# A change to a kernel

A Trainium2 kernel in raw Bass. Each change is traced through the code before it is run; then its result is given, and at the end why.

## The inputs

From the reference program:

~~~python
D_MODEL = 1024
BATCH = 1
SEQ = 256
DEPTH = 1
DEC_BATCH = 8
DEC_SEQ = 8
PAST_LEN = 2048
PAGE_SIZE = 128
MIX_WIDTH = D_MODEL
LRU_WIDTH = MIX_WIDTH // 2
SGU_WIDTH = MIX_WIDTH - LRU_WIDTH
HEAD_DIM = 64
LRU_HEADS = LRU_WIDTH // HEAD_DIM
SGU_HEADS = SGU_WIDTH // HEAD_DIM
N_OUT_GROUPS = MIX_WIDTH // HEAD_DIM
CHUNK = 128
CONV_WIDTH = 4
LRU_C = 8.0
IN_COLS = 2 * LRU_WIDTH + 2 * SGU_WIDTH
N_EXPERTS = 64
TOP_K = 8
EXPERT_DIM = D_MODEL // 4
SHARED_DIM = D_MODEL // 4
ROUTED_SCALE = 2.5
EPS = 1e-6
kernel_name = 'hymba_style_rglru_sgu_moe_adaln_step'
~~~

The reference program's inputs, by name, type and shape:

~~~text
x_prompt: float32 [1, 256, 1024]
x_sample: float32 [8, 8, 1024]
c_prompt: float32 [1, 1024]
c_sample: float32 [8, 1024]
state_lru_h: float32 [1, 8, 512]
state_conv: float32 [1, 8, 3, 512]
ada_w: float32 [1, 1024, 6144]
ada_b: float32 [1, 6144]
norm_mix_g: float32 [1, 1024]
norm_ffn_g: float32 [1, 1024]
w_in: float32 [1, 1024, 2048]
conv_w: float32 [1, 4, 512]
conv_b: float32 [1, 512]
gate_r_w: float32 [1, 8, 64, 64]
gate_r_b: float32 [1, 512]
gate_i_w: float32 [1, 8, 64, 64]
gate_i_b: float32 [1, 512]
lru_lambda: float32 [1, 512]
sgu_norm_g: float32 [1, 512]
sgu_w: float32 [1, 8, 128, 128]
sgu_b: float32 [1, 8, 128]
out_norm_g: float32 [1, 1024]
w_out: float32 [1, 1024, 1024]
router_w: float32 [1, 1024, 64]
router_bias: float32 [1, 64]
exp_w_gate: float32 [1, 64, 1024, 256]
exp_w_up: float32 [1, 64, 1024, 256]
exp_w_down: float32 [1, 64, 256, 1024]
shared_w_gate: float32 [1, 1024, 256]
shared_w_up: float32 [1, 1024, 256]
shared_w_down: float32 [1, 256, 1024]
final_norm_g: float32 [1024]
~~~

## The kernel

This version passes the check below. Parts that the changes do not touch are left out, as marked.

~~~python
from contextlib import ExitStack
import concourse.bass as bass
from concourse import mybir
F32 = mybir.dt.float32
U32 = mybir.dt.uint32
BF16 = mybir.dt.bfloat16
I32 = mybir.dt.int32
ALU = mybir.AluOpType
ACT = mybir.ActivationFunctionType
AX = mybir.AxisListType.X
P = 128
D = 1024
KT = D // P
NPR = 256
NB, NT = 8, 8
T = NPR + NB * NT
TILES = [(0, 128), (128, 128), (256, 64)]
W = 512
CW = 4
CT = W // P
NE = 64
FE = 256
NSEQ = 9
EPS = 1e-6
HALF = D // 2
OOB = 2 * D
SLOTS = 4
# ... lines 28 to 32 left out
def build(nc, io):
    with ExitStack() as ctx:
# ... lines 35 to 42 left out
        gu = [sb(f"gu{s}", [P, KT, 512]) for s in range(SLOTS)]
        dn = sb("dn", [P, SLOTS, 2 * D])
        x = sb("x", [P, 3, D])
        xn = sb("xn", [P, 3, D])
        xT = sb("xT", [P, KT, T])
        mb = sb("mb", [P, 2, 2, D])
        gmod = sb("gmod", [P, 2, D])
        gn = sb("gn", [P, D])
        sh = sb("sh", [P, 3, D])
        et = sb("et", [P, 7296])
        ident = sb("ident", [P, P])
        ones = sb("ones", [P, P])
# ... lines 55 to 59 left out
        chT = sb("chT", [P, CT, 41])
        small = sb("small", [P, 64])
        wrt = sb("wrt", [P, KT, NE])
# ... lines 63 to 69 left out
        hc = sb("hc", [P, CT, 36])
        dnf = dn[:, :, :].rearrange("p s n -> p (s n)")
        def lru(n):
            return dnf[:, n * 1280:(n + 1) * 1280].rearrange("p (c t) -> p c t", c=CT)
        xc, rr, aa, ii, dd, ga = (lru(n) for n in range(6))
# ... lines 75 to 94 left out
        hrow = shf[:, 2560:3072]
        xnf = xn[:, :, :].rearrange("p t n -> p (t n)")
        us = xnf[:, 0:1536].rearrange("p (t n) -> p t n", t=3)
# ... lines 98 to 103 left out
        up = part(512)
        hid_f = part(512)
        hid = hid_f.rearrange("p (s j f) -> p s j f", s=2, j=2)
# ... lines 107 to 116 stand in the diff
        mbf = mb[:, :, :, :].rearrange("p a b n -> p (a b n)")
        score = mbf[:, 0:192].rearrange("p (t e) -> p t e", t=3)
# ... lines 119 to 121 left out
        pos = mbf[:, 768:960].rearrange("p (t e) -> p t e", t=3)
# ... lines 123 to 126 left out
        rsc = mbf[:, 1408:1420]
# ... lines 128 to 138 stand in the diff
        ld_piece = [sem(f"ld_piece{i}") for i in range(SLOTS)]
        ld_gu = [sem(f"ld_gu{i}") for i in range(SLOTS)]
        ld_dn = [sem(f"ld_dn{i}") for i in range(SLOTS)]
        ld_shared_gu, ld_shared_dn = sem("ld_shared_gu"), sem("ld_shared_dn")
# ... lines 143 to 157 left out
        SH_NO = NP
        E_NO = NP + 1
        SH_SLOT = SH_NO % SLOTS
# ... lines 161 to 171 left out
        def dslot(u):
# ... lines 173 to 191 stand in the diff
        vrs = small[:, 9:12]
        s8 = small[:, 12:16]
# ... lines 194 to 198 left out
        def mb_view(w, g):
            return mb[0:P if w == 0 else 64, :, w, :].rearrange("p a (j g n) -> p a j g n", j=2, g=4)[:, :, :, g, :]
        def gmod_view(w, g):
            return gmod[0:P if w == 0 else 64, w, :].rearrange("p (j g n) -> p j g n", j=2, g=4)[:, :, g, :]
        def bc_view(b, n):
            return bank[b][0:n, :].rearrange("p (a j n) -> p a j n", a=2, j=2)
        block = ctx.enter_context(nc.Block())
        @block.sync
        def _(sync):
# ... lines 208 to 239 left out
            def load_dn(r, i, u):
# ... lines 241 to 245 left out
                sync.dma_start(dn[:, dslot(u), :], ed[i * U + u]).then_inc(ld_dn[dslot(u)], 16)
            def back(i, u):
# ... lines 248 to 254 stand in the diff
                load_dn(0, 0, u)
# ... lines 256 to 283 left out
            for t, (t0, n) in enumerate(TILES):
                sync.wait_ge(s["out_done"], t + 1)
                dst = io["y_prompt"][0, t0:t0 + n, :] if t < 2 else io["y_sample"].rearrange("b t n -> (b t) n")
# ... lines 287 to 291 left out
        def _(pool):
# ... lines 293 to 304 left out
            for g in range(4):
                pool.wait_ge(s["spreads"], 2 * g + 2)
                pool.affine_select(out=spread_p[:, :], in_=spread_p[:, :], compare_op=ALU.not_equal, fill=1.0, base=-32 * g,
                                   pattern=[[0, P]], channel_multiplier=1).then_inc(s["spreads"], 1)
# ... lines 309 to 314 stand in the diff
            pool.wait_ge(s["ld_wsn"], 16 * NB)
# ... lines 316 to 394 left out
        def _(act):
            nl = [0]
            def link(ins):
                nl[0] += 1
                ins.then_inc(act_link, 1)
# ... lines 400 to 410 stand in the diff
            act.wait_ge(s["sumsq_v"], 2)
            for t, (t0, n) in enumerate(TILES):
# ... lines 413 to 418 stand in the diff
            for r0, src in rows:
# ... lines 420 to 432 left out
            for b in range(NB):
# ... lines 434 to 443 stand in the diff
                return prj_bank((kind, n))
            act.wait_ge(s["conv_step"], 1)
# ... lines 446 to 472 left out
            def gelu(kind, dst):
                for t, (t0, n) in enumerate(TILES):
                    b = prj(kind, t)
                    if t < 2:
                        act.activation(dst[:, t, :], b[:, :], ACT.Gelu_apprx_tanh).then_inc(s["prj_evac"], 1)
                    else:
                        act.activation(dst[0:64, 2, 0:FE], b[0:64, 0:FE], ACT.Gelu_apprx_tanh).then_inc(s["gelu_half"], 1)
                        act.activation(dst[0:64, 2, FE:W], b[64:P, 0:FE], ACT.Gelu_apprx_tanh).then_inc(s["prj_evac"], 1)
            gelu("v", vv)
            act.wait_ge(s["gelu_half"], 1)
            for t, (t0, n) in enumerate(TILES):
                act.wait_ge(s["prj_evac"], prj_no[("v", t)] + 1)
                act.activation(us[0:n, t, :], vv[0:n, t, :], ACT.Square, accum_out=vss[0:n, t:t + 1]).then_inc(s["gv_sq"], 1)
            act.wait_ge(s["v_rs"], 4)
# ... lines 487 to 499 stand in the diff
            for t, (t0, n) in enumerate(TILES):
                if t == 2:
                    act.wait_ge(s["wout_ready"], 5)
                    act.activation(wo_hi, bank[WO_BANK[4]][64:P, :], ACT.Copy).then_inc(s["wo_moved"], 1)
                act.wait_ge(s["x2_done"], t + 1)
# ... lines 505 to 533 stand in the diff
            def gates(r, i, u):
                e = r * NE + i * U + u
                act.wait_ge(s["gu_done"], e + 1)
# ... lines 537 to 540 left out
            def y1(r, i, u):
                e = r * NE + i * U + u
                act.wait_ge(s["y_ready"], e + 1)
                act.wait_ge(s["idx_ready"], e + 1)
                if not (isinstance(e, int) and e < 2):
                    act.wait_ge(scattered[1], 16 * e - 16)
                act.activation(yo[:, u % 2, 1, :], bank[6][:, :], ACT.Copy, scale=pick_out[:, u, 1, 1:2]).then_inc(s["y1_evac"], 1)
# ... lines 548 to 553 stand in the diff
                        y1(r, i if u else i - 1, (u - 1) % U)
# ... lines 555 to 573 left out
        def _(pe):
            def tp_wait(n):
                if TP[n] >= 2:
                    pe.wait_ge(s["tp_evac"], TP[n] - 1)
                return tp_bank(n)
# ... lines 579 to 582 left out
            def ada(j):
                w = piece("ada", j)
                if j >= 2:
                    pe.wait_ge(s["mod_evac"], j - 1)
                for k in range(KT):
                    for g in range(4):
                        mm = pe.matmul(bank[j % 2][32 * g:32 * g + 32, 0:P], cT[:, k, :], w[:, k, g * P:(g + 1) * P],
                                       start=(k == 0), stop=(k == KT - 1))
                mm.then_inc(s["mod_ready"], 1)
# ... lines 592 to 596 left out
            def channels(kind, j):
                w = piece("in", j)
                for c in range(CT):
                    b = prj_wait(kind, c)
                    for k in range(KT):
                        mm = pe.matmul(b[:, 0:T], w[:, k, c * P:(c + 1) * P], xT[:, k, :], start=(k == 0), stop=(k == KT - 1))
                    mm.then_inc(s["prj_ready"], 1)
            def tile_product(b, t, w, width, ks=range(KT)):
                t0, n = TILES[t]
                for k in ks:
                    if t < 2:
                        mm = pe.matmul(b[:, 0:width], xT[:, k, t0:t0 + n], w[:, k, :], start=(k == 0), stop=(k == KT - 1))
                    else:
                        for c in range(2):
                            mm = pe.matmul(b[64 * c:64 * c + 64, 0:width // 2], xT[:, k, t0:t0 + n],
                                           w[:, k, c * width // 2:(c + 1) * width // 2], start=(k == 0), stop=(k == KT - 1))
                return mm
            def tokens(kind, j):
                w = piece("in", j)
                for t in range(3):
                    tile_product(prj_wait(kind, t), t, w, W).then_inc(s["prj_ready"], 1)
# ... lines 618 to 624 left out
            b = tp_wait("c")
            for k in range(KT):
# ... lines 627 to 637 stand in the diff
                        mm = pe.transpose(b[:, k * P:k * P + n], xn[0:n, t, (4 * h + k) * P:(4 * h + k + 1) * P], ident[0:n, 0:n])
# ... lines 639 to 660 stand in the diff
                for c in range(CT):
                    pe.matmul(prj_wait(kind, c)[:, 0:T], wt[:, c, :], xc[:, c, :], start=True, stop=True).then_inc(s["prj_ready"], 1)
# ... lines 663 to 673 left out
            for g in range(4):
                b = 4 + prj_no[("gm", g)] % 4
# ... lines 676 to 682 stand in the diff
            ada(9)
# ... lines 684 to 698 stand in the diff
                for g in range(8):
# ... lines 700 to 710 stand in the diff
                    b = bank[WO_BANK[2 * t + c]] if t < 2 else bank[WO_BANK[4]]
                    if t < 2:
                        for k in ks:
                            mm = pe.matmul(b[:, :], xT[:, k, t0:t0 + n], w[c][:, k, :], start=(k == 0), stop=(k == KT - 1))
                        if ks[-1] == KT - 1:
                            mm.then_inc(s["wout_ready"], 1)
                if t == 2:
                    for k in ks:
                        for c in range(2):
                            mm = pe.matmul(b[64 * c:64 * c + 64, :], xT[:, k, t0:t0 + n], w[c][:, k, :], start=(k == 0), stop=(k == KT - 1))
                    if ks[-1] == KT - 1:
                        mm.then_inc(s["wout_ready"], 1)
# ... lines 723 to 752 stand in the diff
            pe.wait_ge(s["mod_evac"], 12)
# ... lines 754 to 769 stand in the diff
# ... lines 770 to 773 left out
            for q in range(3):
# ... lines 775 to 809 stand in the diff
                    for t, (t0, n) in enumerate(TILES):
# ... lines 811 to 832 left out
            def gate_up(r, i, u, full):
                e = r * NE + i * U + u
                pe.wait_ge(ld_gu[gslot(u)], 8 * (e - u % SLOTS) + 32)
# ... lines 836 to 842 stand in the diff
# ... lines 843 to 850 left out
                blocks(0).then_inc(s["gu_done"], 1)
# ... lines 852 to 858 stand in the diff
                        mm = pe.transpose(bank[4][:, (2 * b + j) * 64:(2 * b + j + 1) * 64], hid[0:64, b, j, :], ident[0:64, 0:64])
# ... lines 860 to 863 left out
            def down(r, i, u, full):
# ... lines 865 to 871 stand in the diff
# ... lines 872 to 881 left out
            def body(r, i, first=False, last=False):
                now = is_full(r, i, 0)
# ... lines 884 to 889 stand in the diff
# ... lines 890 to 894 left out
                    if before is not None:
# ... lines 896 to 904 stand in the diff
# ... lines 905 to 915 left out
        def _(dve):
            nl = [0]
            def link(ins):
                nl[0] += 1
                ins.then_inc(dve_link, 1)
                dve.wait_ge(dve_link, nl[0])
            def tp_get(n):
                dve.wait_ge(s["tp_ready"], TP[n] + 1)
                return tp_bank(n)
# ... lines 925 to 948 left out
            dve.reciprocal(rstd, rstd).then_inc(s["rs_in"], 1)
            def mod(j):
# ... lines 951 to 958 stand in the diff
                dve.scalar_tensor_tensor(mb[0:64, 1, 1, :], mb[0:64, 1, 1, :], 1.0, gn[0:64, :], ALU.add, ALU.mult).then_inc(s["mod_scaled"], 1)
            def normed(t, done, work):
                n = TILES[t][1]
                w = t // 2
# ... lines 963 to 990 stand in the diff
# ... lines 991 to 1029 left out
            dve.tensor_copy(hc[:, :, 12:36].rearrange("p c (b j) -> p c b j", b=NB), xas[:, :, :, NT:SS]).then_inc(s["conv_done"], 1)
# ... lines 1031 to 1033 left out
                dve.tensor_copy(wT[:, 4 * h:4 * h + 4, :], tp_get(f"w{h}")[:, :].rearrange("p (g q) -> p g q", g=4)).then_inc(s["tp_evac"], 1)
# ... lines 1035 to 1064 left out
                dve.tensor_scalar(dd[:, c, :], tp_get(f"g{c}")[:, 0:T], EPS, None, ALU.add).then_inc(s["tp_evac"], 1)
# ... lines 1066 to 1080 left out
            link(dve.tensor_tensor(ga, ga, dd, ALU.mult))
# ... lines 1082 to 1090 stand in the diff
                sq = wnat[0:n, 0:4, :].rearrange("p g q -> p (g q)")
                bs = (bsT if t < 2 else bsS)[0:n, :].rearrange("p (g o) -> p g o", o=1).to_broadcast([n, 8, 64])
                st = 7 * t
                uu = us[0:n, t, :]
                dve.tensor_tensor(v3(sq), v3(tp_get(f"s{t}")[0:n, :]), bs, ALU.add).then_inc(s["tp_evac"], 1)
                dve.wait_ge(s["tp_evac"], TP[f"s{t}"] + 1)
                dve.wait_ge(s["prj_evac"], prj_no[("u", t)] + 1)
                dve.tensor_tensor(uu, uu, sq, ALU.mult).then_inc(s["yb_step"], 1)
                dve.wait_ge(s["yb_step"], st + 1)
                dve.tensor_tensor(sq, uu, uu, ALU.mult).then_inc(s["yb_step"], 1)
                dve.wait_ge(s["yb_step"], st + 2)
                gs = small[0:n, 16:24]
                dve.tensor_reduce(gs, v3(sq), AX, ALU.add).then_inc(s["yb_step"], 1)
# ... lines 1104 to 1107 left out
                dve.wait_ge(s["yb_step"], st + 5)
# ... lines 1109 to 1124 stand in the diff
                for c in range(2):
# ... lines 1126 to 1137 left out
            def norm2(t):
# ... lines 1139 to 1146 left out
                normed(t, "xn_ready", work)
# ... lines 1148 to 1162 stand in the diff
                return ap.rearrange("p (t o) -> p t o", o=1).to_broadcast([P, 3, NE])
            dve.wait_ge(s["sc_done"], 3)
            dve.wait_ge(s["ld_router"], 32)
# ... lines 1166 to 1169 left out
            for t in range(3):
# ... lines 1171 to 1177 stand in the diff
            link(dve.reciprocal(rsc[:, 0:3], rsc[:, 0:3]))
# ... lines 1179 to 1195 left out
            link(dve.tensor_copy(cnt_i[:, NE:NE + 1], cmax))
# ... lines 1197 to 1211 stand in the diff
                    dve.wait_ge(s["sel_ready"], e)
                for t, (t0, n) in enumerate(TILES):
                    ins = dve.tensor_scalar(sel[0:n, t, :], iota_s[0:n, :], pos[0:n, t, bass.ds(i * U + u, 1)], None, ALU.is_equal)
# ... lines 1215 to 1224 left out
                dve.tensor_scalar(idx[:, u, :], pick_out[:, u, :, 0], halfc[:, 0:1], None, ALU.add).then_inc(s["idx_ready"], 1)
            def xt0(r, i, u):
                dve.wait_ge(s["xt_ready"], r * NE + i * U + u + 1)
                dve.tensor_copy(xt[:, 0].rearrange("p k h n -> p (k h n)"), bank[2][:, :]).then_inc(s["xt0_evac"], 1)
# ... lines 1229 to 1240 left out
            def y0(r, i, u):
# ... lines 1242 to 1260 left out
            def rounds(r):
# ... lines 1262 to 1269 stand in the diff
                    dve.wait_ge(s["sh_evac"], 6)
# ... lines 1271 to 1312 left out
def kernel(**inputs):
# ... lines 1314 to 1318 left out
    for name in _INS:
        a = np.ascontiguousarray(inputs[name])
        arrays[f"in_{name}"] = a
        io[name] = nc.dram_tensor(f"in_{name}", a.shape, mybir.dt.from_np(a.dtype), kind="ExternalInput").ap()
    for name, shape in _OUTS:
        io[name] = nc.dram_tensor(f"out_{name}", shape, F32, kind="ExternalOutput").ap()
# ... lines 1325 to 1327 left out
~~~

## The check

Each version is built for the chip and then run in the instruction-level simulator with its race detector on. The run must end, and the outputs must be finite and agree with the reference within bounds. A version can fail by a data race, a semaphore race, a deadlock, NaN or inf, wrong values, a read of memory that it has not written, or a refusal by the build. The simulator fills memory that was never written with NaN and refuses most reads of bytes that still belong to an earlier tile.

## Change 1, to the kernel above

~~~diff
--- before.py
+++ after.py
@@ -107,10 +107,11 @@
         hT = part(256).rearrange("p (s j n) -> p s j n", s=2, j=2)
         sel = part(384).bitcast(BF16).rearrange("p (t n) -> p t n", t=3)
         yo = part(2048).rearrange("p (a s n) -> p a s n", a=2, s=2)
+        xs_pre = dnf[0:64, 5120:5120 + D]
         shid = et[:, o[0] - 768:o[0] - 512]
         shT = et[:, o[0] - 512:o[0] - 256].rearrange("p (j n) -> p j n", j=2)
         sgs = et[:, o[0] - 256:o[0]]
-        up_s = up[0:64, 0:FE]
+        up_s = hid_f[0:64, 0:FE]
         wo_hi = hid_f[0:64, :]
         sqy = et[:, 3072:4096]
         assert o[0] <= 7296
@@ -128,11 +129,11 @@
         bank = [ctx.enter_context(nc.psum_tensor(f"bank{b}", [P, 512], F32)) for b in range(8)]
         names = """v_out consts consts_v cT_zero spreads blk_zero ld_c ld_x ld_ch ld_adab ld_gn ld_rg ld_sgu ld_wsn ld_rows ld_router
             acc_zeroed zero_ready csilu tp_ready tp_evac mod_ready mod_evac sumsq sumsq_v rs_in rstd_ready
-            bc_ready bc_evac_v bc_evac_a gm_in ffn_in gf_ready gf_in up_moved wo_moved mod_scaled xn_done xn_ready xn_free prj_ready prj_evac conv_step conv_done softp softp_exp
+            bc_ready bc_evac_v bc_evac_a gm_in ffn_in gf_ready gf_in up_moved wo_moved mod_scaled xn_done xn_done_s xn_ready xn_free prj_ready prj_evac conv_step conv_done softp softp_exp
             gates_done expd lru_den lru_sqrt lru_u lru_h ya_sq gms_eps gms_sqrt ya_done msk gv_sq v_rs v_sqrt v_done
             yb_step yb_sqrt out_small_ready out_small wout_ready x2_done x2_sq rs2_in rs2 sc_done route_step routed
             logit_done mask_done tok_written sh_ready sh_act sh_hid sh_down_ready sh_evac final_gn gf_back
-            xg_zero gelu_half sel_built sel_ready idx_ready gate_ready xt_ready xt0_evac xt1_evac gu_done sg_evac up_evac hid_ready
+            xg_zero h_ready h_evac x_pre pool_step gelu_half sel_built sel_ready idx_ready gate_ready xt_ready xt0_evac xt1_evac gu_done sg_evac up_evac hid_ready
             ht_ready ht_evac y_ready y0_evac y1_evac pool_go pad_set pos_shifted flags
             fin_step pre_done fin_sq fin_rs out_done gn_ffn gn_fin hc_done mix_free vq""".split()
         s = {n: sem(n) for n in names}
@@ -173,19 +174,19 @@
             return (1 + u) % SLOTS
         TP = {}
         for n in (["c"] + [f"x{t}{h}" for t in range(3) for h in range(2)] + ["ch", "w0", "w1", "ws"]
-                  + [f"g{c}" for c in range(CT)] + ["s0", "s1", "s2", "hc"] + ["y0", "y1", "y2"]
-                  + [f"z{t}{h}" for t in range(3) for h in range(2)] + ["logit", "pos"] + ["h0", "h1", "h2"]):
+                  + [f"g{c}" for c in range(CT)] + ["s0", "s1", "s2", "y0", "y1", "y2", "hc"]
+                  + [f"z{t}{h}" for t in range(3) for h in range(2)] + ["pos"]):
             TP[n] = len(TP)
         def tp_bank(n):
             return bank[2 + TP[n] % 2]
         PRJ = ([("xa", c) for c in range(CT)] + [("ga", c) for c in range(CT)] + [("r", c) for c in range(CT)]
                + [("i", c) for c in range(CT)] + [("gm", g) for g in range(4)] + [("v", t) for t in range(3)]
-               + [("u", t) for t in range(3)] + [("fp", g) for g in range(4)] + [("fs", g) for g in range(4)])
+               + [("fp", g) for g in range(4)] + [("fs", g) for g in range(4)] + [("u", t) for t in range(3)])
         prj_no = {n: i for i, n in enumerate(PRJ)}
         def prj_bank(n):
             return bank[4 + prj_no[n] % 4]
         WO_BANK = [4, 5, 6, 7, 0]
-        GF_BANK = [1, 7, 0, 6]
+        GF_BANK = [1, 5, 0, 6]
         rstd = small[:, 0:3]
         ssq = small[:, 3:6]
         vss = small[:, 6:9]
@@ -248,7 +249,7 @@
                 return (i, u - 1) if u else (i - 1, U - 1)
             for u in range(3):
                 load_gu(0, 0, u)
-            sync.wait_ge(s["ya_done"], 4 * CT)
+            sync.wait_ge(s["ya_done"], CT)
             sync.wait_ge(s["mix_free"], 1)
             sync.dma_start(dn[:, 0, :], io["shared_w_down"][0].rearrange("(p j) n -> p (j n)", j=2)).then_inc(ld_shared_dn, 16)
             for u in range(2):
@@ -309,6 +310,15 @@
                 ss = spread_s[:, :].rearrange("p (b t) -> p b t", b=NB)
                 pool.affine_select(out=ss, in_=ss, compare_op=ALU.not_equal, fill=1.0, base=-32 * g - 1,
                                    pattern=[[-1, NB], [0, NT]], channel_multiplier=1).then_inc(s["spreads"], 1)
+            pool.wait_ge(s["x_pre"], 3)
+            pool.wait_ge(s["bc_evac_a"], 4)
+            sc1 = mb[0:64, 1, 1, :]
+            pool.tensor_tensor(sc1, sc1, xs_pre, ALU.mult).then_inc(s["pool_step"], 1)
+            pool.wait_ge(s["pool_step"], 1)
+            pool.tensor_tensor(xs_pre, xs_pre, sc1, ALU.add).then_inc(s["pool_step"], 1)
+            pool.wait_ge(s["pool_step"], 2)
+            pool.tensor_tensor(xn[0:64, 2, :].rearrange("t (k p) -> t p k", k=KT), xs_pre.rearrange("t (p k) -> t p k", k=KT),
+                               mb[0:64, 0, 1, :].rearrange("t (p k) -> t p k", k=KT), ALU.add).then_inc(s["xn_done_s"], 1)
             pool.wait_ge(s["ld_sgu"], 16)
             pool.affine_select(out=wnat, in_=wnat, compare_op=ALU.is_ge, fill=0.0, base=0,
                                pattern=[[0, 8], [-1, P]], channel_multiplier=1).then_inc(s["msk"], 1)
@@ -400,11 +410,11 @@
                 act.wait_ge(act_link, nl[0])
             def bc_evac_act():
                 act.wait_ge(s["bc_ready"], 1)
+                for g in range(4):
+                    act.activation(mb_view(1, g), bc_view(g, 64), ACT.Copy).then_inc(s["bc_evac_a"], 1)
+                act.wait_ge(s["bc_ready"], 2)
                 for g in range(2):
                     act.activation(mb_view(0, g), bc_view(4 + g, P), ACT.Copy).then_inc(s["bc_evac_a"], 1)
-                act.wait_ge(s["bc_ready"], 2)
-                for g in range(2):
-                    act.activation(mb_view(1, g), bc_view(g, 64), ACT.Copy).then_inc(s["bc_evac_a"], 1)
             act.wait_ge(s["ld_c"], 32)
             act.activation(crow, crow, ACT.Silu).then_inc(s["csilu"], 1)
             act.wait_ge(s["ld_x"], 32)
@@ -413,6 +423,15 @@
                 act.activation(xn[0:n, t, :], x[0:n, t, :], ACT.Square, accum_out=ssq[0:n, t:t + 1]).then_inc(s["sumsq"], 1)
             act.wait_ge(s["rs_in"], 4)
             act.activation(rstd, rstd, ACT.Sqrt).then_inc(s["rstd_ready"], 1)
+            def xT_back(name, t):
+                t0, n = TILES[t]
+                for h in range(2):
+                    act.wait_ge(s["tp_ready"], TP[f"{name}{t}{h}"] + 1)
+                    act.activation(xT[:, 4 * h:4 * h + 4, t0:t0 + n],
+                                   tp_bank(f"{name}{t}{h}")[:, :].rearrange("p (k n) -> p k n", k=4)[:, :, 0:n], ACT.Copy).then_inc(s["tp_evac"], 1)
+            bc_evac_act()
+            for t in range(3):
+                xT_back("x", t)
             rows = [(0, io["state_conv"][0].rearrange("b j n -> (b j) n")), (24, io["state_lru_h"][0]), (32, io["conv_w"][0]),
                     (36, io["conv_b"]), (37, io["gate_r_b"]), (38, io["gate_i_b"]), (39, io["lru_lambda"]),
                     (40, io["out_norm_g"][:, 0:W])]
@@ -434,10 +453,9 @@
                 act.dma_start(bsS[8 * b:8 * b + 8, :], io["sgu_b"][0, :, 0:NT].rearrange("g p -> p g")).then_inc(s["ld_rows"], 16)
             act.dma_start(wrt[:, :, :], io["router_w"][0].rearrange("(p k) e -> p k e", k=KT)).then_inc(s["ld_router"], 16)
             act.dma_start(rbias[:, :], io["router_bias"].to_broadcast([P, NE])).then_inc(s["ld_router"], 16)
-            bc_evac_act()
             act.wait_ge(s["softp"], 2)
             act.activation(sp[1], sp[1], ACT.Exp, scale=-1.0).then_inc(s["softp_exp"], 1)
-            act.wait_ge(s["mod_scaled"], 2)
+            act.wait_ge(s["x_pre"], 3)
             act.dma_start(gn[:, :], io["norm_ffn_g"].to_broadcast([P, D])).then_inc(s["gn_ffn"], 16)
             def prj(kind, n):
                 act.wait_ge(s["prj_ready"], prj_no[(kind, n)] + 1)
@@ -487,13 +505,14 @@
             act.activation(vrs, vrs, ACT.Sqrt).then_inc(s["v_sqrt"], 1)
             act.wait_ge(s["gms_eps"], 5)
             act.activation(dd, dd, ACT.Sqrt).then_inc(s["gms_sqrt"], 1)
-            act.wait_ge(s["gv_sq"], 3)
-            gelu("u", us)
-            act.wait_ge(s["xn_done"], 3)
+            act.wait_ge(s["xn_done"], 2)
+            act.wait_ge(s["xn_done_s"], 1)
             for w, kind in enumerate(("fp", "fs")):
                 for g in range(4):
                     act.wait_ge(s["prj_ready"], prj_no[(kind, g)] + 1)
                     act.activation(mb_view(w, g), bc_view(4 + prj_no[(kind, g)] % 4, (P, 64)[w]), ACT.Copy).then_inc(s["prj_evac"], 1)
+            act.wait_ge(s["gv_sq"], 3)
+            gelu("u", us)
             for t, (t0, n) in enumerate(TILES):
                 act.wait_ge(s["yb_step"], 7 * t + 6)
                 act.activation(small[0:n, 16:24], small[0:n, 16:24], ACT.Sqrt).then_inc(s["yb_sqrt"], 1)
@@ -505,29 +524,33 @@
                 act.activation(sqy[0:n, :], x[0:n, t, :], ACT.Square, accum_out=ssq[0:n, t:t + 1]).then_inc(s["x2_sq"], 1)
                 act.wait_ge(s["rs2_in"], 2 * t + 2)
                 act.activation(rstd[0:n, t:t + 1], rstd[0:n, t:t + 1], ACT.Sqrt).then_inc(s["rs2"], 1)
+                if t:
+                    xT_back("z", t - 1)
             for g in range(4):
                 b = bc_view(GF_BANK[g], P)
                 act.wait_ge(s["gf_ready"], g + 1)
                 act.activation(gmod_view(0, g), b[:, 0], ACT.Copy).then_inc(s["gf_in"], 1)
                 act.activation(gmod_view(1, g), b[0:64, 1], ACT.Copy).then_inc(s["gf_in"], 1)
-            act.wait_ge(s["tp_ready"], TP["logit"] + 1)
+            xT_back("z", 2)
             act.wait_ge(s["pad_set"], 2)
-            for t, (t0, n) in enumerate(TILES):
-                act.activation(score[0:n, t, :], tp_bank("logit")[0:n, t * NE:(t + 1) * NE], ACT.Sigmoid).then_inc(s["sc_done"], 1)
+            act.wait_ge(s["logit_done"], 3)
+            for t, (t0, n) in enumerate(TILES):
+                act.activation(score[0:n, t, :], bank[7][0:n, t * NE:(t + 1) * NE], ACT.Sigmoid).then_inc(s["sc_done"], 1)
             for t, (t0, n) in enumerate(TILES):
                 act.wait_ge(s["sh_ready"], t + 1)
+                if t == 2:
+                    act.activation(up_s, bank[4 + t][64:P, 0:FE], ACT.Copy).then_inc(s["up_moved"], 1)
                 if t:
                     act.wait_ge(s["sh_hid"], t)
-                if t == 2:
-                    act.activation(up_s, bank[4 + t][64:P, 0:FE], ACT.Copy).then_inc(s["up_moved"], 1)
                 act.activation(sgs[0:n, :], bank[4 + t][0:n, 0:FE], ACT.Silu).then_inc(s["sh_act"], 1)
+            def shared_out(t):
+                n = TILES[t][1]
+                for c in range(2):
+                    act.wait_ge(s["sh_down_ready"], min(2 * t + c, 4) + 1)
+                    b = bank[5 + c][:, :] if t < 2 else bank[5][64 * c:64 * c + 64, :]
+                    act.activation(sh[0:n, t, c * HALF:(c + 1) * HALF], b, ACT.Copy).then_inc(s["sh_evac"], 1)
             act.wait_ge(s["out_small"], 64)
-            for t, (t0, n) in enumerate(TILES):
-                for c in range(2):
-                    q = min(2 * t + c, 4)
-                    b = bank[q % 2][64:P, :] if 2 * t + c == 5 else bank[q % 2][0:n, :]
-                    act.wait_ge(s["sh_down_ready"], q + 1)
-                    act.activation(sh[0:n, t, c * HALF:(c + 1) * HALF], b, ACT.Copy).then_inc(s["sh_evac"], 1)
+            shared_out(0)
             def xt1(r, i, u):
                 act.wait_ge(s["xt_ready"], r * NE + i * U + u + 1)
                 act.activation(xt[:, 1].rearrange("p k h n -> p (k h n)"), bank[3][:, :], ACT.Copy).then_inc(s["xt1_evac"], 1)
@@ -548,6 +571,9 @@
             def body(r, i, first=False, last=False):
                 for u in range(U):
                     gates(r, i, u)
+                    if first and u == 0 and r == 0:
+                        shared_out(1)
+                        shared_out(2)
                     if not (last and u == U - 1):
                         xt1(r, i + (u + 1) // U, (u + 1) % U)
                     if not (first and u == 0):
@@ -627,11 +653,19 @@
                 mm = pe.transpose(b[:, 32 * k:32 * k + NSEQ], crow[:, k::KT], ident[0:NSEQ, 0:NSEQ])
             mm.then_inc(s["tp_ready"], 1)
             pe.wait_ge(s["tp_evac"], 1)
+            def keep_warm(n, b=4):
+                for _ in range(n):
+                    pe.matmul(bank[b][:, 0:P], ones[:, :], ident[:, :], start=True, stop=True)
             for j in range(4):
                 ada(j)
+                if j in (1, 2):
+                    keep_warm(16 * j)
             def turn(name, done, t):
                 t0, n = TILES[t]
-                pe.wait_ge(s[done], t + 1)
+                if done == "xn_done" and t == 2:
+                    pe.wait_ge(s["xn_done_s"], 1)
+                else:
+                    pe.wait_ge(s[done], t + 1)
                 for h in range(2):
                     b = tp_wait(f"{name}{t}{h}")
                     for k in range(4):
@@ -639,22 +673,25 @@
                     mm.then_inc(s["tp_ready"], 1)
             pe.wait_ge(s["spreads"], 10)
             pe.wait_ge(s["mod_evac"], 4)
-            for w in range(2):
+            for w in (1, 0):
                 for g in range(4):
                     mm = spread(g if w else 4 + g, w, g, 0, 4)
                 mm.then_inc(s["bc_ready"], 1)
+            pe.wait_ge(s["bc_evac_a"], 4)
+            keep_warm(16, 0)
             for t in range(3):
                 turn("x", "xn_done", t)
+            pe.wait_ge(s["tp_evac"], TP["x21"] + 1)
+            channels("xa", 0)
             pe.wait_ge(s["ld_ch"], 16 * 8)
             b = tp_wait("ch")
             for c in range(CT):
                 mm = pe.transpose(b[:, 41 * c:41 * c + 41], chrow[0:41, c * P:(c + 1) * P], ident[0:41, 0:41])
             mm.then_inc(s["tp_ready"], 1)
-            pe.wait_ge(s["tp_evac"], TP["x21"] + 1)
-            channels("xa", 0)
             ada(4)
             ada(5)
             channels("ga", 1)
+            ada(6)
             pe.wait_ge(s["ld_rg"], 64)
             pe.wait_ge(s["conv_done"], 1)
             for kind, wt in (("r", wr), ("i", wi)):
@@ -676,7 +713,6 @@
                 prj_wait("gm", g)
                 spread(b, 0, g, 4, 6)
                 spread(b, 1, g, 4, 6, FE).then_inc(s["prj_ready"], 1)
-            ada(6)
             ada(7)
             tokens("v", 3)
             ada(8)
@@ -684,15 +720,16 @@
             pe.wait_ge(s["ya_sq"], 2)
             for c in range(CT):
                 pe.matmul(tp_wait(f"g{c}")[:, 0:T], blk[:, :], dd[:, c, :], start=True, stop=True).then_inc(s["tp_ready"], 1)
-            tokens("u", 2)
-            ada(10)
-            ada(11)
             def spread_ffn(w, kind):
                 for g in range(4):
                     prj_wait(kind, g)
                     spread(4 + prj_no[(kind, g)] % 4, w, g, 6, 10).then_inc(s["prj_ready"], 1)
             pe.wait_ge(s["mod_evac"], 10)
             spread_ffn(0, "fp")
+            spread_ffn(1, "fs")
+            tokens("u", 2)
+            ada(10)
+            ada(11)
             pe.wait_ge(s["v_done"], 3)
             for t, (t0, n) in enumerate(TILES):
                 b = tp_wait(f"s{t}")
@@ -700,11 +737,10 @@
                     w = wT[:, g, :] if t < 2 else wsT[0:64, g, :]
                     mm = pe.matmul(b[0:n, g * 64:(g + 1) * 64], w, vv[0:n, t, g * 64:(g + 1) * 64], start=True, stop=True)
                 mm.then_inc(s["tp_ready"], 1)
-            spread_ffn(1, "fs")
             w = [piece("out", 0), piece("out", 1)]
             pe.wait_ge(s["prj_evac"], len(PRJ))
             pe.wait_ge(s["mod_evac"], 12)
-            pe.wait_ge(s["ya_done"], 4 * CT)
+            pe.wait_ge(s["ya_done"], CT)
             def wout(t, ks):
                 t0, n = TILES[t]
                 for c in range(2):
@@ -723,30 +759,38 @@
             for t in range(3):
                 wout(t, range(4))
             pe.wait_ge(s["lru_h"], 2)
-            b = tp_wait("hc")
-            for c in range(CT):
-                mm = pe.transpose(b[0:36, c * P:(c + 1) * P], hc[:, c, :], ident[:, :])
-            mm.then_inc(s["tp_ready"], 1)
-            for t, (t0, n) in enumerate(TILES):
+            def turn_y(t):
+                n = TILES[t][1]
                 pe.wait_ge(s["yb_step"], 7 * t + 7)
                 b = tp_wait(f"y{t}")
                 for k in range(4):
                     mm = pe.transpose(b[:, k * P:k * P + n], us[0:n, t, k * P:(k + 1) * P], ident[0:n, 0:n])
                 mm.then_inc(s["tp_ready"], 1)
-            for t in range(3):
-                pe.wait_ge(s["tp_evac"], TP[f"y{t}"] + 1)
-                wout(t, range(4, KT))
+            turn_y(0)
+            turn_y(1)
+            pe.wait_ge(s["tp_evac"], TP["y0"] + 1)
+            wout(0, range(4, KT))
+            turn_y(2)
+            pe.wait_ge(s["tp_evac"], TP["y1"] + 1)
+            wout(1, range(4, KT))
+            b = tp_wait("hc")
+            for c in range(CT):
+                mm = pe.transpose(b[0:36, c * P:(c + 1) * P], hc[:, c, :], ident[:, :])
+            mm.then_inc(s["tp_ready"], 1)
+            pe.wait_ge(s["tp_evac"], TP["y2"] + 1)
+            wout(2, range(4, KT))
             def shared_gu(t):
                 tile_product(bank[4 + t], t, gu[SH_SLOT], 2 * FE).then_inc(s["sh_ready"], 1)
             def logits(t):
                 t0, n = TILES[t]
-                b = tp_bank("logit")
                 for k in range(KT):
-                    mm = pe.matmul(b[0:n, t * NE:(t + 1) * NE], xT[:, k, t0:t0 + n], wrt[:, k, :], start=(k == 0), stop=(k == KT - 1))
-                return mm
+                    mm = pe.matmul(bank[7][0:n, t * NE:(t + 1) * NE], xT[:, k, t0:t0 + n], wrt[:, k, :], start=(k == 0), stop=(k == KT - 1))
+                mm.then_inc(s["logit_done"], 1)
             turn("z", "xn_ready", 0)
             pe.wait_ge(s["tp_evac"], TP["z01"] + 1)
             pe.wait_ge(ld_shared_gu, 32)
+            pe.wait_ge(s["ld_router"], 32)
+            logits(0)
             shared_gu(0)
             turn("z", "xn_ready", 1)
             pe.wait_ge(s["x2_done"], 3)
@@ -754,16 +798,13 @@
             for g in range(4):
                 spread(GF_BANK[g], 0, g, 10, 12)
                 spread(GF_BANK[g], 1, g, 10, 12, FE).then_inc(s["gf_ready"], 1)
+            pe.wait_ge(s["tp_evac"], TP["z11"] + 1)
+            logits(1)
             turn("z", "xn_ready", 2)
             pe.wait_ge(s["tp_evac"], TP["z21"] + 1)
-            pe.wait_ge(s["ld_router"], 32)
-            tp_wait("logit")
-            for t in range(3):
-                mm = logits(t)
-            mm.then_inc(s["tp_ready"], 1)
-            shared_gu(1)
+            logits(2)
             pe.wait_ge(s["gf_in"], 8)
-            shared_gu(2)
+            tile_product(bank[5], 1, gu[SH_SLOT], 2 * FE, range(4))
             pe.wait_ge(s["mask_done"], 1)
             b = tp_wait("pos")
             for t, (t0, n) in enumerate(TILES):
@@ -775,35 +816,12 @@
                 m = TILES[q][1]
                 mm = pe.matmul(b[:, 3 * NE:4 * NE], ones[0:m, :], mask[0:m, q, :], start=(q == 0), stop=(q == 2))
             mm.then_inc(s["tp_ready"], 1)
-            for t, (t0, n) in enumerate(TILES):
-                pe.wait_ge(s["sh_hid"], t + 1)
-                b = tp_wait(f"h{t}")
-                for j in range(2):
-                    mm = pe.transpose(b[:, j * P:j * P + n], shid[0:n, j * P:(j + 1) * P], ident[0:n, 0:n])
-                mm.then_inc(s["tp_ready"], 1)
-                pe.wait_ge(s["tp_evac"], TP[f"h{t}"] + 1)
-                if t == 0:
-                    pe.wait_ge(ld_shared_dn, 16)
-                if t:
-                    pe.wait_ge(s["sh_evac"], 2 * t - 1)
-                if t == 2:
-                    for j in range(2):
-                        for c in range(2):
-                            mm = pe.matmul(bank[0][64 * c:64 * c + 64, :], shT[:, j, 0:n],
-                                           dn[:, 0, j * D + c * HALF:j * D + (c + 1) * HALF], start=(j == 0), stop=(j == 1))
-                    mm.then_inc(s["sh_down_ready"], 1)
-                for c in range(2 if t < 2 else 0):
-                    if t == 1 and c == 1:
-                        pe.wait_ge(s["sh_evac"], 2)
-                    for j in range(2):
-                        mm = pe.matmul(bank[c][:, :], shT[:, j, 0:n],
-                                       dn[:, 0, j * D + c * HALF:j * D + (c + 1) * HALF], start=(j == 0), stop=(j == 1))
-                    mm.then_inc(s["sh_down_ready"], 1)
+            tile_product(bank[5], 1, gu[SH_SLOT], 2 * FE, range(4, KT)).then_inc(s["sh_ready"], 1)
             def pick(r, i, u):
                 e = r * NE + i * U + u
                 pe.wait_ge(s["sel_built"], e + 1)
                 if isinstance(e, int) and e == 0:
-                    pe.wait_ge(s["sh_hid"], 3)
+                    pe.wait_ge(s["sc_done"], 3)
                 else:
                     pe.wait_ge(s["gate_ready"], e)
                 for b in range(2):
@@ -836,7 +854,7 @@
                 pe.wait_ge(s["xt0_evac"], e + 1)
                 pe.wait_ge(s["xt1_evac"], e + 1)
                 if isinstance(e, int) and e < 2:
-                    pe.wait_ge(s["sh_evac"], 6)
+                    pe.wait_ge(s["gf_in"], 8)
                 else:
                     pe.wait_ge(s["up_evac"], e - 1)
                 w = gu[gslot(u)]
@@ -852,7 +870,9 @@
             def turn_h(r, i, u, full):
                 e = r * NE + i * U + u
                 pe.wait_ge(s["hid_ready"], e + 1)
-                if not (isinstance(e, int) and e == 0):
+                if isinstance(e, int) and e == 0:
+                    pe.wait_ge(s["h_evac"], 3)
+                else:
                     pe.wait_ge(s["ht_evac"], e)
                 def half(b):
                     for j in range(2):
@@ -865,7 +885,9 @@
                 e = r * NE + i * U + u
                 pe.wait_ge(ld_dn[dslot(u)], 4 * (e - u % SLOTS) + 16)
                 pe.wait_ge(s["ht_evac"], e + 1)
-                if not (isinstance(e, int) and e == 0):
+                if isinstance(e, int) and e == 0:
+                    pe.wait_ge(s["sh_evac"], 6)
+                else:
                     pe.wait_ge(s["y0_evac"], e)
                     pe.wait_ge(s["y1_evac"], e)
                 def blocks(b):
@@ -884,6 +906,9 @@
                 before = None if first else is_full(r, i - 1, U - 1)
                 for u in range(U):
                     gate_up(r, i, u, now)
+                    if first and u == 0 and r == 0:
+                        shared_down(1)
+                        shared_down(2)
                     if before is not None:
                         turn_h(r, i if u else i - 1, (u - 1) % U, before)
                     if not (last and u >= U - 2):
@@ -896,9 +921,41 @@
                         down(r, i if u else i - 1, (u - 1) % U, before)
                     before, now = now, after
                 return before
+            def shared_down(t):
+                t0, n = TILES[t]
+                pe.wait_ge(s["sh_hid"], t + 1)
+                if t:
+                    pe.wait_ge(s["h_evac"], t)
+                for j in range(2):
+                    mm = pe.transpose(bank[4][:, j * P:j * P + n], shid[0:n, j * P:(j + 1) * P], ident[0:n, 0:n])
+                mm.then_inc(s["h_ready"], 1)
+                if t == 0:
+                    pe.wait_ge(ld_shared_dn, 16)
+                    pe.wait_ge(s["sh_hid"], 2)
+                    pe.wait_ge(s["sh_act"], 3)
+                else:
+                    pe.wait_ge(s["sh_evac"], 2 * t)
+                pe.wait_ge(s["h_evac"], t + 1)
+                def product(c, j):
+                    dst = bank[5 + c][:, :] if t < 2 else bank[5][64 * c:64 * c + 64, :]
+                    return pe.matmul(dst, shT[:, j, 0:n], dn[:, 0, j * D + c * HALF:j * D + (c + 1) * HALF],
+                                     start=(j == 0), stop=(j == 1))
+                if t < 2:
+                    for c in range(2):
+                        product(c, 0)
+                        product(c, 1).then_inc(s["sh_down_ready"], 1)
+                else:
+                    for j in range(2):
+                        product(0, j)
+                        mm = product(1, j)
+                    mm.then_inc(s["sh_down_ready"], 1)
             def rounds(r):
                 pick(r, 0, 0)
+                if r == 0:
+                    shared_gu(2)
                 pick(r, 0, 1)
+                if r == 0:
+                    shared_down(0)
                 turn_x(r, 0, 0, is_full(r, 0, 0))
                 body(r, 0, first=True)
                 with pe.Fori(1, NE // U - 1) as i:
@@ -951,8 +1008,15 @@
                 dve.wait_ge(s["mod_ready"], j + 1)
                 dve.tensor_tensor(mods[:, j, :], bank[j % 2][:, 0:P], adab[:, j, :], ALU.add).then_inc(s["mod_evac"], 1)
             dve.wait_ge(s["ld_adab"], 64)
-            for j in range(4):
+            for j in range(3):
                 mod(j)
+            work = dnf[:, 2560:2560 + 2 * D]
+            dve.wait_ge(s["rstd_ready"], 1)
+            dve.wait_ge(s["ld_gn"], 16)
+            for t, (t0, n) in enumerate(TILES):
+                dst = work[:, t * D:(t + 1) * D] if t < 2 else xs_pre
+                dve.scalar_tensor_tensor(dst, x[0:n, t, :], rstd[0:n, t:t + 1], gn[0:n, :], ALU.mult, ALU.mult).then_inc(s["x_pre"], 1)
+            mod(3)
             def scales(sm_gn, gn_count):
                 dve.wait_ge(s[sm_gn], gn_count)
                 dve.scalar_tensor_tensor(mb[:, 1, 0, :], mb[:, 1, 0, :], 1.0, gn[:, :], ALU.add, ALU.mult).then_inc(s["mod_scaled"], 1)
@@ -963,28 +1027,16 @@
                 link(dve.scalar_tensor_tensor(work[0:n, :], x[0:n, t, :], rstd[0:n, t:t + 1], mb[0:n, 1, w, :], ALU.mult, ALU.mult))
                 dve.tensor_tensor(xn[0:n, t, :].rearrange("t (k p) -> t p k", k=KT), work[0:n, :].rearrange("t (p k) -> t p k", k=KT),
                                   mb[0:n, 0, w, :].rearrange("t (p k) -> t p k", k=KT), ALU.add).then_inc(s[done], 1)
-            dve.wait_ge(s["bc_ready"], 1)
-            for g in range(2, 4):
-                link(dve.tensor_copy(mb_view(0, g), bc_view(4 + g, P)))
             dve.wait_ge(s["bc_ready"], 2)
             for g in range(2, 4):
-                link(dve.tensor_copy(mb_view(1, g), bc_view(g, 64)))
-            dve.wait_ge(s["bc_evac_a"], 4)
-            scales("ld_gn", 16)
-            dve.wait_ge(s["rstd_ready"], 1)
-            dve.wait_ge(s["mod_scaled"], 2)
-            work = dnf[:, 5120:5120 + D]
-            for t in range(3):
-                normed(t, "xn_done", work)
-                if t < 2:
-                    dve.wait_ge(s["xn_done"], t + 1)
-            def xT_get(name, t):
-                t0, n = TILES[t]
-                for h in range(2):
-                    dve.tensor_copy(xT[:, 4 * h:4 * h + 4, t0:t0 + n],
-                                    tp_get(f"{name}{t}{h}")[:, :].rearrange("p (k n) -> p k n", k=4)[:, :, 0:n]).then_inc(s["tp_evac"], 1)
-            for t in range(3):
-                xT_get("x", t)
+                dve.tensor_copy(mb_view(0, g), bc_view(4 + g, P)).then_inc(s["bc_evac_v"], 1)
+            dve.wait_ge(s["bc_evac_v"], 2)
+            dve.wait_ge(s["bc_evac_a"], 6)
+            for t in range(2):
+                w = work[:, t * D:(t + 1) * D]
+                link(dve.scalar_tensor_tensor(w, mb[:, 1, 0, :], 1.0, w, ALU.add, ALU.mult))
+                dve.tensor_tensor(xn[:, t, :].rearrange("t (k p) -> t p k", k=KT), w.rearrange("t (p k) -> t p k", k=KT),
+                                  mb[:, 0, 0, :].rearrange("t (p k) -> t p k", k=KT), ALU.add).then_inc(s["xn_done"], 1)
             dve.wait_ge(s["tp_evac"], TP["x21"] + 1)
             dve.memset(small[:, 60:61], 0.0).then_inc(s["xn_free"], 1)
             dve.tensor_copy(chT[:, :, :], tp_get("ch")[:, 0:41 * CT].rearrange("p (c r) -> p c r", c=CT)).then_inc(s["tp_evac"], 1)
@@ -1082,9 +1134,10 @@
             mod(10)
             mod(11)
             for c in range(CT):
-                for _ in range(4):
-                    ins = dve.tensor_scalar(xT[:, c, _ * 80:(_ + 1) * 80], ga[:, c, _ * 80:(_ + 1) * 80], chT[:, c, 40:41], None, ALU.mult)
-                    ins.then_inc(s["ya_done"], 1)
+                dve.tensor_scalar(xT[:, c, :], ga[:, c, :], chT[:, c, 40:41], None, ALU.mult).then_inc(s["ya_done"], 1)
+            def y_back(t):
+                t0, n = TILES[t]
+                dve.tensor_copy(xT[:, 4:8, t0:t0 + n], tp_get(f"y{t}")[:, :].rearrange("p (k n) -> p k n", k=4)[:, :, 0:n]).then_inc(s["tp_evac"], 1)
             for t, (t0, n) in enumerate(TILES):
                 def v3(ap):
                     return ap.rearrange("p (g d) -> p g d", g=8)
@@ -1109,16 +1162,14 @@
                 dve.reciprocal(gs, gs).then_inc(s["yb_step"], 1)
                 dve.wait_ge(s["yb_sqrt"], t + 1)
                 dve.tensor_tensor(v3(uu), v3(uu), gs.rearrange("p (g o) -> p g o", o=1).to_broadcast([n, 8, 64]), ALU.mult).then_inc(s["yb_step"], 1)
-            dve.tensor_copy(hrow[0:36, :], tp_get("hc")[0:36, :]).then_inc(s["tp_evac"], 1)
-            dve.wait_ge(s["tp_evac"], TP["hc"] + 1)
-            dve.memset(small[:, 62:63], 0.0).then_inc(s["hc_done"], 1)
-            for t, (t0, n) in enumerate(TILES):
-                dve.tensor_copy(xT[:, 4:8, t0:t0 + n], tp_get(f"y{t}")[:, :].rearrange("p (k n) -> p k n", k=4)[:, :, 0:n]).then_inc(s["tp_evac"], 1)
+                if t:
+                    y_back(t - 1)
+            y_back(2)
             dve.memset(small[:, 63:64], 0.0).then_inc(s["mix_free"], 1)
             dve.wait_ge(s["gm_in"], 4)
             dve.wait_ge(s["prj_evac"], len(PRJ))
             scales("gn_ffn", 16)
-            dve.wait_ge(s["mod_scaled"], 4)
+            dve.wait_ge(s["mod_scaled"], 2)
             work = et[:, 4096 + HALF:4096 + HALF + D]
             def residual(t):
                 n = TILES[t][1]
@@ -1148,15 +1199,15 @@
                 dve.wait_ge(s["xn_ready"], t + 1)
             residual(0)
             norm2(0)
+            dve.tensor_copy(hrow[0:36, :], tp_get("hc")[0:36, :]).then_inc(s["tp_evac"], 1)
+            dve.wait_ge(s["tp_evac"], TP["hc"] + 1)
+            dve.memset(small[:, 62:63], 0.0).then_inc(s["hc_done"], 1)
             residual(1)
             dve.wait_ge(s["x2_done"], 2)
-            xT_get("z", 0)
             norm2(1)
             residual(2)
             dve.wait_ge(s["x2_done"], 3)
-            xT_get("z", 1)
             norm2(2)
-            xT_get("z", 2)
             dve.memset(score[64:P, 2, :], 0.5).then_inc(s["pad_set"], 1)
             dve.memset(pos[64:P, 2, :], 0.0).then_inc(s["pad_set"], 1)
             def over_e(ap):
@@ -1171,7 +1222,6 @@
                 dve.match_replace(rest[:, t, :], top[:, t, :], biased[:, t, :], -3.0e38).then_inc(s["route_step"], 1)
             dve.wait_ge(s["route_step"], 6)
             dve.tensor_scalar(mask, rest, -3.0e38, None, ALU.is_equal).then_inc(s["mask_done"], 1)
-            dve.memset(small[:, 59:60], 0.0).then_inc(s["tp_evac"], 1)
             dve.wait_ge(s["mask_done"], 1)
             link(dve.tensor_tensor(score, score, mask, ALU.mult))
             link(dve.tensor_reduce(rsc[:, 0:3], score, AX, ALU.add))
@@ -1197,15 +1247,21 @@
             dve.tensor_copy(cnt_i[:, 0:NE], b[:, 3 * NE:4 * NE]).then_inc(s["tp_evac"], 1)
             dve.wait_ge(s["tp_evac"], TP["pos"] + 1)
             dve.memset(small[:, 58:59], 0.0).then_inc(s["flags"], 1)
-            for t, (t0, n) in enumerate(TILES):
+            def shared_hidden(t):
+                n = TILES[t][1]
                 dve.wait_ge(s["sh_act"], t + 1)
                 if t == 2:
                     dve.wait_ge(s["up_moved"], 1)
                 if t:
-                    dve.wait_ge(s["tp_ready"], TP[f"h{t - 1}"] + 1)
+                    dve.wait_ge(s["h_ready"], t)
                 dve.tensor_tensor(shid[0:n, :].rearrange("t (j p) -> t p j", j=2), sgs[0:n, :].rearrange("t (p j) -> t p j", j=2),
                                   (bank[4 + t][0:n, FE:2 * FE] if t < 2 else up_s).rearrange("t (p j) -> t p j", j=2), ALU.mult).then_inc(s["sh_hid"], 1)
-                dve.tensor_copy(shT[:, :, 0:n], tp_get(f"h{t}")[:, 0:2 * P].rearrange("p (j n) -> p j n", j=2)[:, :, 0:n]).then_inc(s["tp_evac"], 1)
+            def shared_turned(t):
+                n = TILES[t][1]
+                dve.wait_ge(s["h_ready"], t + 1)
+                if t:
+                    dve.wait_ge(s["sh_down_ready"], 2 * t)
+                dve.tensor_copy(shT[:, :, 0:n], bank[4][:, 0:2 * P].rearrange("p (j n) -> p j n", j=2)[:, :, 0:n]).then_inc(s["h_evac"], 1)
             def select(r, i, u):
                 e = r * NE + i * U + u
                 if not (isinstance(e, int) and e == 0):
@@ -1262,8 +1318,17 @@
                 select(r, 0, 0)
                 index(r, 0, 0)
                 select(r, 0, 1)
+                if r == 0:
+                    shared_hidden(0)
                 index(r, 0, 1)
+                if r == 0:
+                    shared_turned(0)
+                    shared_hidden(1)
                 xt0(r, 0, 0)
+                if r == 0:
+                    shared_turned(1)
+                    shared_hidden(2)
+                    shared_turned(2)
                 body(r, 0, first=True)
                 if r == 0:
                     dve.wait_ge(s["gf_in"], 8)
~~~

### Trace

1. Diff in order.
   - Aliases: `xs_pre` is `dnf[0:64, 5120:6144]`. `up_s` moves into `hid_f`.
   - Semaphores: new `xn_done_s`, `h_ready`, `h_evac`, `x_pre`, `pool_step`.
   - `TP`: `y0 y1 y2` now come before `hc`; `logit` and `h0..h2` are dropped. `PRJ`: `u` goes last. `GF_BANK[1]` changes from 7 to 5.
   - Sync: the `ya_done` threshold is CT.
   - Pool: computes the sample tile of `xn`.
   - ACT: evacuates banks 0-3 first, then 4 and 5. It takes over the `xT` copies, evacuates `fp`/`fs` before `u`, reads logits from bank 7, and evacuates shared outputs from banks 5 and 6.
   - PE: `keep_warm`, swapped `bc_ready` order, `ada(6)` earlier, `turn_y` interleaved with `wout`, split logits, and `shared_down` in the expert pipeline.
   - DVE: `x_pre` products, `bc_evac_v`, `y_back` inside the output loop, later `hc` copy, `shared_hidden`/`shared_turned`.

2. Normalization, sample tile. Pool waits `x_pre` 3 and `bc_evac_a` 4. ACT's first four increments are all `mb_view(1, g)`, so both rows of `mb[0:64, :, 1]` exist. The two in-place operations, a product and a sum, are followed by the waits for `pool_step` 1 and 2. All operands are SBUF, which matters because the Trainium skill's PSUM page says GpSimd cannot touch PSUM. The result is x·rstd·g·(1+scale)+shift, and `turn` waits `xn_done_s` for t=2.

3. Prompt tiles. Does DVE read `work` before its own `x_pre` product lands? `mod(3)` follows those products on DVE. Its `mod_evac` 4 releases PE, whose `bc_ready` 2 DVE then awaits. That chain passes through a later DVE completion, and the Vector queue is strict FIFO. `bc_evac_v` 2 and `bc_evac_a` 6 cover the four groups of w=0.

4. PE start. `keep_warm` writes bank 4 before the w=0 spread on the same queue, and bank 0 only after `bc_evac_a` 4. It reads `ones`, whose writer and PE wait are in left-out lines; no finding rests on that. `x00` uses bank 3, last read by ACT's g=3 copy, which is inside `bc_evac_a` 4.

5. `PRJ`: v is 20-22, fp 23-26, fs 27-30, u 31-33. PE issues v, fp, fs, u, and ACT evacuates in the same order. Piece order is unchanged: `ada(6)` passes only gate products, spreads and transposes, and `u` still sits between `ada(9)` and `ada(10)`. ACT rewrites `mb` after `xn_done` 2 and `xn_done_s` 1, its last earlier readers. `gelu("u", us)` keeps its `gv_sq` 3 wait.

6. `TP` by hand: c=0, x=1..6, ch=7, w0=8, w1=9, ws=10, g=11..14, s0=15, s1=16, s2=17, y0=18, y1=19, y2=20, hc=21, z=22..27, pos=28. Banks are `2 + TP % 2`: s0 in 3, s1 in 2, s2 in 3, y0 in 2, y1 in 3, y2 in 2. Reuse is guarded by `pe.wait_ge(s["tp_evac"], TP[n] - 1)`. That means "item n-2 has been evacuated" only if evacuations occur in TP order. Do they?

7. The DVE loop over TILES:
   - t=0: `tp_get("s0")` add, `tp_evac` becomes 16. Ends at `yb_step` 7.
   - t=1: s1 add, `tp_evac` 17. Ends at `yb_step` 14. Then `if t: y_back(t - 1)` copies y0, `tp_evac` 18.
   - t=2: s2 add, `tp_evac` 19. Then `y_back(1)` gives 20.
   - After the loop, `y_back(2)` gives 21.
   The y0 evacuation therefore comes before the s2 evacuation, although `TP` places s2 (17) before y0 (18).

8. PE side. All three `s` products are issued before `wout(t, range(4))`. `turn_y(0)` waits `yb_step` 7 and `tp_evac` 17, so s1 has left bank 2; that is safe. `turn_y(1)` waits `yb_step` 14 and then `tp_evac` >= 18. The value 18 is meant to show s2 gone from bank 3, but `y_back(0)` supplies it. PE may then transpose y1 into bank 3, all 128 partitions and columns 0..511.

9. Is anything else ordering that write after the s2 read? DVE's s2 read is `dve.tensor_tensor(v3(sq), v3(tp_get("s2")[0:64, :]), bs, ALU.add)`, gated only by `tp_ready` 18, met long before. It is issued after `y_back(0)`. Between `turn_y(0)` and `turn_y(1)` PE has no wait. `turn_y(1)` has only the two waits above, neither of which needs the s2 read. The earlier `lru_h` 2 and `ya_done` waits concern other data. Nothing orders PE's write of bank 3 against DVE's read of bank 3, partitions 0-63. The PSUM page of the Trainium skill makes such an overlap in one bank and quadrant a collision that the hardware does not arbitrate. The old order (all `s` evacuated, then hc, then y) had no such crossing.

10. A second effect of the same miscount. At t=2, `dve.wait_ge(s["tp_evac"], TP["s2"] + 1)` asks for 18, already reached through y0. So it does not cover the add that wrote `sq`, and `uu * sq` follows. The `prj_evac` wait between them was met at an unrelated time. The Vector page says the DRAIN does not make a same-engine read-after-write safe, so this too is unordered.

11. Semaphore kind: the y0, s2 and y1 increments all come from DVE in a fixed sequence. The threshold is passed deterministically, so the fault lies in the memory left unprotected.

12. Bank 7 for logits. `logits(0)` comes before PE's `x2_done` 3 wait, and bank 7 holds `wout` t=1, c=1. Is it overwritten early? PE first waits `tp_evac` `TP["z01"] + 1`. ACT makes that copy in its t=1 trip, after `x2_done` 2, so `residual(1)` is finished. The hc copy precedes `residual(1)` on DVE, so z evacuations cannot overtake it.

13. `gf` spreads use banks 1, 5, 0, 6 after `x2_done` 3. The first bank 5 shared product waits `gf_in` 8. `shared_down(0)` waits `sh_hid` 2 and `sh_act` 3 before banks 5 and 6. The single bank 5 output for t=2 waits `sh_evac` 4. `turn_h` waits `h_evac` 3 on bank 4, and the first `down` waits `sh_evac` 6. No cycle appears: each shared stage is issued in the same relative order on PE, DVE and ACT.

14. Weighing. The step 8 fault lies on the main path of every run: `tp_evac` 18 comes from y0 before the s2 read is issued. PE's bank 3 write and DVE's bank 3 read are unordered, and the `sq` hazard follows in the same trip. Both come before any shared-expert or routing work. A race report on memory is forecast ahead of the wrong values it could cause.

Verdict before the run: it fails with a data race (chance of passing: 4 in 100).

### Result

The version failed with a data race.

~~~text
PsumBankConflict: PSUM bank conflict (core 0): PE WRITE(bank3) and the earlier DVE READ(bank3) both use PSUM bank 3, partitions 0-31, and nothing orders them: the earlier instruction is DVE instruction #151 and engine PE is only synchronized with DVE instructions through #150.
Prior Instruction I-15229 : DVE TensorTensor wait:S[tp_ready]>=18 out=[dt.float32@et_set+1388:[[7296, 64], [1, 512]]] in=[dt.float32@bank3_set:[[512, 64], [1, 512]], dt.float32@et_set+7028:[[7296, 64], [1, 8], [0, 64]]] op=AluOpType.add  update:S[tp_evac]++1
Current Instruction I-6622 :  PE Matmult wait:S[tp_evac]>=18 out=[dt.float32@bank3_set:[[512, 128], [1, 128]]] in=[dt.float32@ident_set:[[128, 128], [1, 128]], dt.float32@xn_set+512:[[3072, 128], [1, 128]]] start_tensor_calc=True stop_tensor_calc=True is_transpose=True tile_size=(128, 128) tile_position=(0, 0) 
~~~

## Trying a fix

Steps 6 to 10 already found this. Prior I-15229 is the s2 add, with `tp_ready` 18; current I-6622 is the y1 transpose into bank 3, with `tp_evac` 18, the count that `y_back(0)` supplied first. The evacuations must follow `TP` order, s2 before y0.

~~~diff
--- before.py
+++ after.py
@@ -1148,4 +1148,6 @@
                 dve.tensor_tensor(v3(sq), v3(tp_get(f"s{t}")[0:n, :]), bs, ALU.add).then_inc(s["tp_evac"], 1)
                 dve.wait_ge(s["tp_evac"], TP[f"s{t}"] + 1)
+                if t == 2:
+                    y_back(0)
                 dve.wait_ge(s["prj_evac"], prj_no[("u", t)] + 1)
                 dve.tensor_tensor(uu, uu, sq, ALU.mult).then_inc(s["yb_step"], 1)
@@ -1163,6 +1165,6 @@
                 dve.wait_ge(s["yb_sqrt"], t + 1)
                 dve.tensor_tensor(v3(uu), v3(uu), gs.rearrange("p (g o) -> p g o", o=1).to_broadcast([n, 8, 64]), ALU.mult).then_inc(s["yb_step"], 1)
-                if t:
-                    y_back(t - 1)
+                if t == 2:
+                    y_back(1)
             y_back(2)
             dve.memset(small[:, 63:64], 0.0).then_inc(s["mix_free"], 1)
~~~

Evacuations now run s0, s1, s2, y0, y1, y2, so `tp_evac` 18 means s2 for both the y1 transpose and the wait behind `sq`. Counts 19 to 21 keep their meanings. No cycle appears: y0 needs `yb_step` 7 and `tp_evac` 17, and y1 needs `yb_step` 14 and 18, all supplied before the matching `y_back`. The main risk is a second fault in the shared-expert or routing code, which the first stopped from showing. Chance of passing: 77 in 100.

The patched version read memory that it had not written, or went out of bounds.

~~~text
RuntimeError: Attempt to read data for psum tensor bank1 (id: 2) accessed memory that's partially uninitialized
~~~

### A second try, on top of the first

The bank conflict is gone and another fault that it hid now shows. The message names only `bank1`, neither reader nor bytes. Printed whole-bank writes to bank 1 were the old shared products, `bank[c]` with c=1; change 1 moves them to banks 5 and 6. What remains are `ada`, columns 0 to 127, and spreads: with w=1, likely partitions 0 to 63 only, as the readers take. Partitions 64 to 127, columns 256 to 511, then stay unwritten. `gate_up` waits `up_evac` `e - 1`, so its banks likely alternate, expert 1 taking bank 1; without `full` it likely skips the second block, while its left-out evacuation reads it anyway. Bank 0 was filled by `wout(2, ...)`. Bank 1 needs finite data once, before the experts. After `bc_evac_a` 4 its readers are done and PE already reads `ones` and `ident` there.

~~~diff
--- before.py
+++ after.py
@@ -680,4 +680,6 @@
             pe.wait_ge(s["bc_evac_a"], 4)
             keep_warm(16, 0)
+            for q in range(4):
+                pe.matmul(bank[1][:, q * P:(q + 1) * P], ones[:, :], ident[:, :], start=True, stop=True)
             for t in range(3):
                 turn("x", "xn_done", t)
~~~

Four products of 128 columns fill all 512 columns of bank 1 on 128 partitions with 1.0, so a later read of a skipped block finds finite data, as in the first kernel. `mod_evac` 4 and `bc_evac_a` 4 cover the earlier readers, and the next `ada` follows on the same queue. No count or space changes. The risk is that the reader sits elsewhere, or that a further fault in the moved shared-expert stages appears. Chance of passing: 77 in 100.

The patched version passed the check.

The run confirms that the two patches together suffice in the simulator; they were not run on a chip. The first restores order: `y_back(0)` now comes behind the s2 add and the wait for it. The second was not tested alone; its columns 0 to 255 look unneeded by its own account. The reader in the left-out lines of `gate_up` and its evacuation was guessed, and no run names it. The patch gives such a read defined bytes, not a product of its own; whether those bytes can reach a result is not shown by the printed lines.

## Why change 1 failed

A count in a shared semaphore proves an item done only when it cannot be reached before that item is done. The wait `pe.wait_ge(s["tp_evac"], TP[n] - 1)` takes its count from the numbering, so for y1 the count 18 must not be reachable before the s2 add is done. Before the change all three s adds preceded the hc and y copies, which protected these lines.

The second fault has another rule: an evacuation may take in columns that its product skipped only if something wrote them before. In the first kernel `bank[c][:, :]` with c=1 in the shared products filled bank 1. The change moved those products to `bank[5 + c]`, and nothing took over the filling. That the reader is the expert evacuation remains likely, not shown.

A chip is exposed to the first fault too (not run). The Trainium skill's PSUM page says that a PE write and a VectorE read at the same time in one bank and quadrant are not arbitrated: they raise `PSUM_COLLISION`, and reads return wrong data. Even without a same-cycle overlap, y1 could overwrite unread s2 values.

The trace in hindsight. Steps 6 to 9 decided the first failure, and they hold.

Step 10's second hazard was real in the code though no message reports it. The patched version does not have it, since 18 is again the s2 add's own increment and `y_back(0)` comes after the wait for it.

Steps 12 and 13 followed who overwrites or reads each moved bank, but the trace did not ask which bytes of bank 1 lost their only writer when the shared products left it. That is the likely source of the second failure, which showed only once the first was mended.

Step 4 (the writer of `ones`) and step 5 (what `ada(6)` passes, and the piece order) rested partly on left-out lines. The passing run reported nothing against either.

To carry over. When a change moves evacuations that share one counting semaphore, list the increments in the consumer's issue order beside the numbering table, and check that no threshold, the read-after-write waits of the evacuating engine included, can be reached before the item it stands for is done. When it moves products to another bank, check also whether a later read of the old bank relied on the bytes they wrote.
